# A change to a kernel

A Trainium2 kernel in raw Bass. Each change is traced through the code before it is run; then its result is given, and at the end why.

## The inputs

From the reference program:

~~~python
D_MODEL = 1024
BATCH = 1
SEQ = 1024
DEPTH = 2
DEC_BATCH = 8
DEC_SEQ = 1
PAST_LEN = 256
PAGE_SIZE = 128
N_A_LAYERS = DEPTH // 2
N_B_LAYERS = DEPTH - N_A_LAYERS
HG_HEADS = 8
HG_DK = D_MODEL // HG_HEADS
HG_DV = D_MODEL // HG_HEADS
CHUNK = 64
DA_HEADS = 4
DA_HEAD_DIM = D_MODEL // (2 * DA_HEADS)
Q_BLOCK = 128
N_BUCKETS = 32
MAX_DISTANCE = 128
D_FF = ((-(-8 * D_MODEL // 3)) + 255) // 256 * 256
EPS = 1e-6
kernel_name = 'yoco_hgrn2_diffattn_decode_step'
_drawn_inputs = setup_inputs
def setup_inputs(seed: int = 0) -> dict:
    key = jax.random.key(seed)
    ks = jax.random.split(key, 26)
    n_pages = PAST_LEN // PAGE_SIZE
    n_used = DEC_BATCH * n_pages
    n_pool = n_used + max(1, n_used // 4)
    f32 = jnp.float32
    def nrm(k, shape, scale):
        return jax.random.normal(k, shape, f32) * scale
    def gain(k, shape):
        return 1.0 + 0.02 * jax.random.normal(k, shape, f32)
    kv_shape = (n_pool, PAGE_SIZE, DA_HEADS, 2 * DA_HEAD_DIM)
    page_table = jax.random.permutation(ks[5], n_pool)[:n_used].reshape(DEC_BATCH, n_pages).astype(jnp.int32)
    return {
        'x_prompt': nrm(ks[0], (BATCH, SEQ, D_MODEL), 1.0),
        'x_sample': nrm(ks[1], (DEC_BATCH, DEC_SEQ, D_MODEL), 1.0),
        'cache_k': nrm(ks[2], kv_shape, 1.0),
        'cache_v': nrm(ks[3], kv_shape, 1.0),
        'state_hgrn': nrm(ks[4], (N_A_LAYERS, DEC_BATCH, HG_HEADS, HG_DK, HG_DV), 0.3),
        'page_table': page_table,
        'w_in_a': nrm(ks[6], (N_A_LAYERS, D_MODEL, 4 * D_MODEL), D_MODEL ** -0.5),
        'lower_bound': nrm(ks[7], (N_A_LAYERS + 1, D_MODEL), 0.1),
        'gnorm_a': gain(ks[8], (N_A_LAYERS, D_MODEL)),
        'w_out_a': nrm(ks[9], (N_A_LAYERS, D_MODEL, D_MODEL), D_MODEL ** -0.5),
        'w_q_b': nrm(ks[10], (N_B_LAYERS, D_MODEL, D_MODEL), D_MODEL ** -0.5),
        'lambda_q1': nrm(ks[11], (N_B_LAYERS, DA_HEAD_DIM), 0.1),
        'lambda_k1': nrm(ks[12], (N_B_LAYERS, DA_HEAD_DIM), 0.1),
        'lambda_q2': nrm(ks[13], (N_B_LAYERS, DA_HEAD_DIM), 0.1),
        'lambda_k2': nrm(ks[14], (N_B_LAYERS, DA_HEAD_DIM), 0.1),
        'subln_b': gain(ks[15], (N_B_LAYERS, 2 * DA_HEAD_DIM)),
        'w_out_b': nrm(ks[16], (N_B_LAYERS, D_MODEL, D_MODEL), D_MODEL ** -0.5),
        'kv_norm': gain(ks[17], (D_MODEL,)),
        'w_kv': nrm(ks[18], (D_MODEL, 2 * D_MODEL), D_MODEL ** -0.5),
        'rel_bias': nrm(ks[19], (N_BUCKETS, DA_HEADS), 0.5),
        'norm_mix': gain(ks[20], (DEPTH, D_MODEL)),
        'norm_ffn': gain(ks[21], (DEPTH, D_MODEL)),
        'w_gate_up': nrm(ks[22], (DEPTH, D_MODEL, 2 * D_FF), D_MODEL ** -0.5),
        'w_down': nrm(ks[23], (DEPTH, D_FF, D_MODEL), D_FF ** -0.5),
        'norm_final': gain(ks[24], (D_MODEL,)),
    }
def setup_inputs(seed=0):
    import zlib
    import numpy as np
    out = dict(_drawn_inputs(seed))
    spreads = {}
    factors = {'gnorm_a': 4.17,
     'lambda_q2': 64.0,
     'lambda_k2': 29.721,
     'subln_b': 28.805,
     'kv_norm': 2.875,
     'norm_ffn': 2.76,
     'norm_final': 7.886,
     'lambda_q1': 2.81}
    for name, (base, spread) in spreads.items():
        noise = np.random.default_rng([zlib.crc32(name.encode()), seed]).standard_normal(out[name].shape)
        drawn = base * np.exp(spread * noise) if base else spread * noise
        out[name] = __import__('jax').numpy.asarray(drawn.astype(out[name].dtype))
    for name, factor in factors.items():
        out[name] = (out[name] * factor).astype(out[name].dtype)
    return out
~~~

## The kernel

This version passes the check below. Parts that the changes do not touch are left out, as marked.

~~~python
import math
from contextlib import ExitStack
import numpy as np
import concourse.bass as bass
from concourse import mybir
F32 = mybir.dt.float32
F32R = mybir.dt.float32r
BF16 = mybir.dt.bfloat16
I32 = mybir.dt.int32
U16 = mybir.dt.uint16
ALU = mybir.AluOpType
ACT = mybir.ActivationFunctionType
AX = mybir.AxisListType.X
P = 128
D = 1024
C = D // P
SEQ = 1024
NB = SEQ // P
DEC = 8
T = SEQ + DEC
# ... lines 21 to 51 left out
def build(nc, i, o):
    ctx = ExitStack()
    with ctx:
# ... lines 55 to 65 left out
        xh_at = cursor[0]
        XH = place("act_hi", [P, C, T], F32R)
        xl_at = cursor[0]
        XL = place("act_lo", [P, C, T], F32R)
        XH32 = at("act_hi_scratch", [P, C, T], F32, xh_at)
        XL32 = at("act_whole", [P, C, T], F32, xl_at)
        WST = place("w_stage", [P, SLAB])
        w_slots_at = cursor[0]
        WH = [place(f"w_hi{s}", [P, SLAB], F32R) for s in range(2)]
        WL = [place(f"w_lo{s}", [P, SLAB], F32R) for s in range(2)]
        rs_at = cursor[0]
        RS = place("rstd", [P, T])
        ident = place("ident", [P, P])
        ones = place("ones", [P, P])
        pick = place("pick", [P, 16])
        CT = place("vectors", [P, 80])
        lbv = place("lower_bound_cols", [P, C])
        oml = place("one_minus_lb", [P, C])
        tmp8 = place("tmp8", [P, 3 * C])
        lam = place("lam", [P, 8])
        epst = place("eps_col", [P, 1])
        lnt = place("ln_table", [P, 1])
        c31 = place("far_bias", [P, AH])
        stat = place("stats", [P, 2, 8])
        s0e = place("eps_s0_squared", [P, AH, NB])
        ms = place("mean_square", [P, NB])
        rfac = place("row_factor", [P, NB])
        frs = place("final_rstd", [P, NB + 1])
        KS = place("k_sample", [P, C, DEC])
        VSF = place("v_sample", [P, C, DEC])
        QS = place("q_sample", [P, C, DEC])
        PT = place("page_ids", [1, DEC * NPG], I32)
        arena = (cursor[0] + 63) // 64 * 64
        assert arena + 65536 <= nc.sbuf_usable_end, (arena, nc.sbuf_usable_end)
        PS = ctx.enter_context(nc.psum_tensor("ps", [P, 8, 512], F32))
        x_spill = nc.dram_tensor("x_spill", (P, C * T), F32, kind="Internal").ap()
        o_spill = nc.dram_tensor("o_spill", (P, C * T), F32, kind="Internal").ap()
        q_rows = nc.dram_tensor("q_sample_rows", (DEC, D), F32, kind="Internal").ap()
        dist_rows = nc.dram_tensor("dist_rows", (AH, 384), F32, kind="Internal").ap()
        IO_BEFORE = (NB + 1, 0)
        def sem(name):
            return ctx.enter_context(nc.semaphore(name))
        w_hi = sem("w_hi")
        w_scaled = sem("w_scaled")
        w_split = sem("w_split")
# ... lines 111 to 117 stand in the diff
        whole_ready = sem("whole_ready")
        norm_sq = sem("norm_sq")
        hi_ready = sem("hi_ready")
        x_spilled = sem("x_spilled")
        norm_acc = sem("norm_acc")
        proj_full = sem("proj_full")
        proj_free = sem("proj_free")
        ffn_down_full = sem("ffn_down_full")
        ffn_silu = sem("ffn_silu")
        ffn_prod = sem("ffn_prod")
        ffn_gu_full = sem("ffn_gu_full")
        ffn_h_ready = sem("ffn_h_ready")
        ffn_down_free = sem("ffn_down_free")
        ffn_hh = sem("ffn_hh")
        hg_free = sem("hg_free")
        hg_full = sem("hg_full")
        hg_f_ready = sem("hg_f_ready")
        hg_k_ready = sem("hg_k_ready")
        hg_diag_full = sem("hg_diag_full")
        hg_qp_ready = sem("hg_qp_ready")
        hg_tot = sem("hg_tot")
        hg_p_full = sem("hg_p_full")
        hg_spread_done = sem("hg_spread_done")
        hg_s_ready = sem("hg_s_ready")
        hg_vt_full = sem("hg_vt_full")
        hg_vt_ready = sem("hg_vt_ready")
        hg_kst_full = sem("hg_kst_full")
        hg_kst_ready = sem("hg_kst_ready")
        hg_kv_full = sem("hg_kv_full")
        hg_state_ready = sem("hg_state_ready")
        hg_state_out = sem("hg_state_out")
        hg_o_full = sem("hg_o_full")
        hg_o_copied = sem("hg_o_copied")
        hg_vb_full = sem("hg_vb_full")
        s0_in = sem("s0_in")
        hg_s0f = sem("hg_s0f")
        hg_s1_ready = sem("hg_s1_ready")
        s1_out = sem("s1_out")
        hg_os_full = sem("hg_os_full")
        hg_os_copied = sem("hg_os_copied")
        hg_osq = sem("hg_osq")
        hg_on_full = sem("hg_on_full")
        hg_oln = sem("hg_oln")
        hg_ors = sem("hg_ors")
        hg_on = sem("hg_on")
# ... lines 163 to 234 left out
        xs_in = sem("xs_in")
# ... lines 236 to 238 left out
        vec_full = sem("vec_full")
        lam_full = sem("lam_full")
        ys_full = sem("ys_full")
        vec_ready = sem("vec_ready")
        vec_exp = sem("vec_exp")
        vec_step = sem("vec_step")
        chunk_in = [sem(f"chunk_in{c}") for c in range(C)]
        io_full = [sem(f"io_full{s}") for s in range(2)]
        io_copied = [sem(f"io_copied{s}") for s in range(2)]
# ... lines 248 to 269 left out
        xs = part("x_stage", [P, NB, D])
        xss = part("x_stage_sample", [DEC, D])
# ... lines 272 to 365 left out
        LAST_ROWS_A = [(), (), (0,), (2,), (4,), (6,), (), ()]
        LAST_ROWS_B = [(), (), (1,), (3,), (5,), (7,), (), ()]
        SCORES_MID = {1: 0, 3: 3, 5: 6}
        SCORES_END = {1: 1, 2: 2, 3: 4, 4: 5, 5: 7}
        LAST = (AH - 1) * NB
        EARLY_ROWS = 6
        FILL_A = [(4,), (6,), (8,), (10,), (11,), (12,), (13,), (15,)]
        FILL_B = [(5,), (7,), (9,), (), (), (), (14,), ()]
        WOB_TILES = ([(s, 2 * s + m, t) for s in range(4) for m in range(2) for t in range(2)]
                     + [(s, (2 * s + m) % C, 2) for s in range(2, 6) for m in range(2)])
        def rows_a(h, n):
            return () if h == 0 else (LAST_ROWS_A if h == AH - 1 else ROWS_A)[n]
        def rows_b(h, n):
            return () if h == 0 else (LAST_ROWS_B if h == AH - 1 else ROWS_B)[n]
        def fills(table, h, n):
            return [12 * h + r for r in table[n] if 12 * h + r < 12 * AH]
        def block_span(b):
            return slice(b * P, T if b == NB - 1 else (b + 1) * P)
        @block.sync
        def _(sp):
            def slab(n, parts):
                sp.wait_ge(w_split, n + OPENED)
                for dst, src in parts:
                    sp.dma_start(dst, src).then_inc(w_staged, 16)
            st8 = WST[:].rearrange("p (k m n) -> p k m n", k=C, m=2)
            w_in = i["w_in_a"][0].rearrange("(k p) n -> p k n", p=P)
            wd_st = WST[:].rearrange("p (k n) -> p k n", k=2)
            def square(n0, count, wmat, start=0):
                src = wmat.rearrange("(k p) n -> p k n", p=P)
                st = WST[:].rearrange("p (k n) -> p k n", k=C)
                with sp.Fori(start, count) as j:
                    slab(j + n0, [(st[:, 4 * u:4 * u + 4, :], src[:, 4 * u:4 * u + 4, bass.ds(j * 256, 256)])
                                  for u in range(2)])
            def ffn(n0, l):
                gu = i["w_gate_up"][l].rearrange("(k p) n -> p k n", p=P)
                dn = i["w_down"][l].rearrange("(j k p) n -> j p k n", k=2, p=P)
                def gate_up(n, c):
                    slab(n, [(st8[:, :, u, :], gu[:, :, bass.ds(c * P + u * DFF, P)]) for u in range(2)])
                def down(n, j):
                    slab(n, [(wd_st[:, u:u + 1, :], dn[bass.ds(j, 1), :, u:u + 1, :].squeeze(0))
                             for u in range(2)])
                gate_up(n0, 0)
                gate_up(n0 + 1, 1)
                with sp.Fori(0, NPAIR - 1) as j:
                    gate_up(j * 3 + n0 + 2, j * 2 + 2)
                    gate_up(j * 3 + n0 + 3, j * 2 + 3)
# ... lines 412 to 420 stand in the diff
                                     for u in range(2)])
            def out_early(n0, wmat, start, count):
                src = wmat.rearrange("(k p) n -> p k n", p=P)
                st = WST[:].rearrange("p (k n) -> p k n", k=C)
                with sp.Fori(start, count) as j:
                    slab(j + n0, [(st[:, 3 * u:3 * u + 3, :], src[:, 3 * u:3 * u + 3, bass.ds(j * 256, 256)])
                                  for u in range(2)])
            def out_late(n, wmat):
                src = wmat.rearrange("(k p) n -> p k n", p=P)
                slab(n, [(wd_st[:, u:u + 1, :], src[:, EARLY + u:EARLY + u + 1, :]) for u in range(2)])
            out_early(S_WOA, i["w_out_a"][0], 0, 4)
            out_late(S_WOA + 4, i["w_out_a"][0])
            ffn(S_F0, 0)
            square(S_Q, 4, i["w_q_b"][0])
            w_kv = i["w_kv"].rearrange("(k p) n -> p k n", p=P)
            w_out_b = i["w_out_b"][0].rearrange("(k p) n -> p k n", p=P)
            st = WST[:].rearrange("p (k n) -> p k n", k=C)
            def columns(n, src, c0):
                slab(n, [(st[:, 4 * u:4 * u + 4, :], src[:, 4 * u:4 * u + 4, c0:c0 + 256]) for u in range(2)])
            for h in range(AH):
                columns(S_KV + 2 * h, w_kv, 256 * h)
                columns(S_KV + 2 * h + 1, w_kv, D + 256 * h)
            columns(S_WOB, w_out_b, 0)
            kc = i["cache_k"].rearrange("n t h d -> n t (h d)")
            vc = i["cache_v"].rearrange("n t h d -> n t (h d)")
            def page(cache, dst, signal, b, g):
                pid = sp.value_load(PT[0:1, 2 * b + g:2 * b + g + 1], min_val=0, max_val=i["cache_k"].shape[0] - 1)
                sp.dma_start(dst[:], cache[bass.ds(pid, 1)].squeeze(0)).then_inc(signal, 16)
            def query(b):
                sp.dma_start(QBC[b % 2][:], bass.AP(q_rows.tensor, b * D, [[0, P], [1, D]])).then_inc(dq_in[b % 2], 16)
            def v_pages(b):
                for g in range(NPG):
                    page(vc, VPG[b % 4][g], v_page_in[b % 4], b, g)
            sp.wait_ge(pt_in, 16)
            sp.wait_ge(dq_stored, 16)
            sp.wait_ge(at_av_full, 3 * NB + OPENED)
            sp.wait_ge(v_out[0], 16 * 12)
            sp.wait_ge(kv_turned, 36)
            query(0)
            for b in range(DEC):
                if b:
                    sp.wait_ge(pg_scored, b + OPENED)
                page(kc, KPG[0], k_page_in, b, 0)
                if b:
                    sp.wait_ge(d_halves, b)
# ... lines 466 to 471 left out
            sp.wait_ge(at_av_full, AH * NB + OPENED)
            sp.wait_ge(v_out[1], 16 * 12)
            v_pages(0)
            v_pages(1)
            sp.wait_ge(pg_scored, DEC + OPENED)
            sp.wait_ge(d_halves, DEC)
# ... lines 478 to 480 left out
            for b in range(4, DEC):
                sp.wait_ge(pv_full, b - 3)
# ... lines 483 to 487 left out
            for b in range(NB):
                sp.wait_ge(io_copied[0], IO_BEFORE[0] + b + 1)
                sp.wait_ge(io_copied[1], IO_BEFORE[1] + b + 1)
                sp.dma_start(y_rows[b], YT[b][:]).then_inc(y_out[b % 2], 16)
            sp.wait_ge(io_copied[0], IO_BEFORE[0] + NB + 1)
            sp.dma_start(o["y_sample"].rearrange("b a d -> (b a) d"), YS[:]).then_inc(y_out[0], 16)
            sp.wait_ge(y_out[0], 16 * (NB // 2 + 1))
            sp.wait_ge(y_out[1], 16 * NB // 2)
        @block.gpsimd
        def _(pool):
# ... lines 498 to 504 left out
            step(g.memset(ident[:], 0.0))
            step(g.affine_select(out=ident[:], in_=ident[:], compare_op=ALU.not_equal, fill=1.0, base=0,
                                 pattern=[[-1, P]], channel_multiplier=1))
            step(g.memset(ones[:], 1.0))
# ... lines 509 to 524 left out
            def split(n, cols=SLAB, gain=None):
# ... lines 526 to 544 left out
                for part in parts:
                    last = g.tensor_tensor(hi[:, part], WST[:, part], ones[:, 0:1].to_broadcast([P, quarter]), ALU.mult)
# ... lines 547 to 573 left out
        def _(pe):
# ... lines 575 to 587 left out
            def norm_sum(ph):
                pe.wait_ge(norm_acc, (nth(ph) + 1) * (C - 1))
                pe.matmul(PS[:, 6, :], ones[:], RS[:, 0:512], start=True, stop=True)
                pe.matmul(PS[:, 7, :], ones[:], RS[:, 512:SEQ], start=True, stop=True).then_inc(late_ss_full, 1)
            def norm_sum_sample(ph):
                pe.wait_ge(late_ln, 2 * LATE.index(ph) + 1)
                pe.matmul(PS[:, 6, 0:DEC], ones[:], RS[:, SEQ:T], start=True, stop=True).then_inc(late_ss_full, 1)
# ... lines 595 to 633 left out
                            if m == 0 and t == 0:
                                pe.wait_ge(ffn_down_full, downs * 24 + F * 12 + OPENED)
                                retire(ffn_gu_full, c * 6 + F * 6)
                def down(p, par, slot, n, before):
                    pe.wait_ge(w_split, n + 1 + OPENED)
                    pe.wait_ge(ffn_h_ready, p * 6 + (F * 3 + 6))
                    wh = WH[slot][:].rearrange("p (k n) -> p k n", k=2)
                    wl = WL[slot][:].rearrange("p (k n) -> p k n", k=2)
                    for m in range(C):
                        for t in range(NT):
                            q = 3 * m + t
                            pe.wait_ge(ffn_down_free, p * 24 + (F * 12 + q + 1))
                            for k in range(2):
                                last = split_product(PS[:, 6 + q % 2, 0:TS], wh[:, k, m * P:(m + 1) * P],
                                                     wl[:, k, m * P:(m + 1) * P], HH[par][:, k, tile(t)],
                                                     HL[par][:, k, tile(t)], k == 0, k == 1)
                            last.then_inc(ffn_down_full, 1)
                            if q == 0:
                                retire(*before)
                gate_up(0, n0 % 2, n0, 0, first=True)
                gate_up(1, (n0 + 1) % 2, n0 + 1, 0)
                for j in range((NPAIR - 1) // 2):
                    for u in range(2):
                        n = n0 + 2 + 3 * u
                        gate_up(j * 4 + 2 * u + 2, n % 2, j * 6 + n, j * 2 + u)
                        gate_up(j * 4 + 2 * u + 3, (n + 1) % 2, j * 6 + n + 1, j * 2 + u)
                        down(j * 2 + u, u, (n + 2) % 2, j * 6 + n + 2,
                             (ffn_gu_full, j * 24 + (F * 6 + 12 * u + 24)))
                down(NPAIR - 1, (NPAIR - 1) % 2, (n0 + 3 * NPAIR - 1) % 2, n0 + 3 * NPAIR - 1,
                     (ffn_down_full, F * 12 + 24 * (NPAIR - 1) + OPENED))
            pe.sem_inc(ffn_down_free, 2)
            pe.sem_inc(proj_free, 6)
            pe.sem_inc(w_used, 1)
            pe.wait_ge(consts, 1)
            for b in range(NB):
                pe.wait_ge(chunk_in[b], 16)
                if b > 2:
                    pe.wait_ge(io_copied[0], b - 2)
                for c in range(C):
                    last = pe.transpose(PS[:, 2 * (b % 3) + c // 4, c % 4 * P:(c % 4 + 1) * P], xs[:, b, c * P:(c + 1) * P], ident[:])
                last.then_inc(io_full[0], 1)
            pe.wait_ge(vec_in, 16 * 11)
            pe.transpose(PS[:, 7, 0:78], RS[0:78, 0:P], ident[0:78, 0:78]).then_inc(vec_full, 1)
            pe.wait_ge(xs_in, 16)
            pe.wait_ge(io_copied[0], 6)
# ... lines 679 to 692 stand in the diff
                pe.wait_ge(hg_free, idx + 1)
                group(s, m, t, t).then_inc(hg_full, 1)
                if m == 0 and t == 0:
                    retire(hg_full, idx)
            def hg_part(h, q):
                s, m, t = q // 6, q // 3 % 2, q % 3
                hg_group(h * 2 + s, s, m, t, h * 12 + q)
            def hg_norm(h):
                pe.wait_ge(hg_osq, h + 1)
                pe.wait_ge(hg_state_ready, (h + 1) * NB)
                for t in range(NT):
                    last = pe.matmul(PS[:, 5 + t, 0:TS], ones[:], RS[:, tile(t)], start=True, stop=True)
                last.then_inc(hg_on_full, 1)
            def hg_turn_v(h):
                pe.wait_ge(hg_free, h * 12 + 15)
                pe.wait_ge(hg_state_ready, h * NB)
                pe.wait_ge(hg_oln, h)
                for b in range(NB):
                    last = pe.transpose(PS[:, 5 + b // 4, (b % 4) * P:(b % 4 + 1) * P], V[:, b * P:(b + 1) * P], ident[:])
                    if b % 4 == 3:
                        last.then_inc(hg_vt_full, 1)
            def hg_diagonal(h):
                pe.wait_ge(hg_free, h * 12 + 6)
                pe.wait_ge(hg_k_ready, h + 1)
                pe.wait_ge(hg_o_copied, h * 2)
                for c in range(NB):
                    cs = slice(c * P, (c + 1) * P)
                    last = pe.matmul(PS[:, 3 + c // 4, (c % 4) * P:(c % 4 + 1) * P], K[h % 2][:, cs], Q[h % 2][:, cs],
                                     start=True, stop=True)
                last.then_inc(hg_diag_full, 1)
            def hg_level(h, l):
                half = LEVELS[l] // 2
                if l:
                    pe.wait_ge(hg_spread_done, h * NL + l)
                else:
                    pe.wait_ge(hg_qp_ready, h + 1)
                pe.wait_ge(hg_s_ready, h * (NL + 1) + max(l, 1))
                q = Q[h % 2][:, 0:SEQ].rearrange("p (c n u m) -> p c n u m", c=NB, u=2, m=half)
                for c in range(NB):
                    last = pe.matmul(PS[:, 3 + l % 2, c * 64:(c + 1) * 64], K[h % 2][:, c * P:(c + 1) * P], q[:, c, :, 1, :],
                                     start=True, stop=True)
                last.then_inc(hg_p_full, 1)
            def hg_spread_v(h):
                pe.wait_ge(hg_vt_ready, h * 2 + 2)
                for b in range(DEC):
                    last = pe.matmul(PS[:, 5 + b // 4, (b % 4) * P:(b % 4 + 1) * P],
                                     V[:, SEQ + b:SEQ + b + 1].to_broadcast([P, P]), ident[:], start=True, stop=True)
                last.then_inc(hg_vb_full, 1)
            def hg_turn_k(h):
                pe.wait_ge(hg_spread_done, (h + 1) * NL)
                pe.wait_ge(hg_s1_ready, (h + 1) * DEC)
                for c in range(NB):
                    last = pe.transpose(PS[:, 5 + c // 4, (c % 4) * P:(c % 4 + 1) * P], K[h % 2][:, c * P:(c + 1) * P], ident[:])
# ... lines 746 to 894 left out
            def kv_turn(g):
# ... lines 896 to 903 left out
                for b in range(3 if t < 2 else 2):
                    src = KTB[h % 2][:, u, (3 * t + b) * P:(3 * t + b + 1) * P] if u < 2 else VF[u - 2][:, b * P:(b + 1) * P]
                    last = pe.transpose(PS[:, 2, b * P:(b + 1) * P], src, ident[:])
# ... lines 907 to 926 left out
            def at_turn_weights(i):
# ... lines 928 to 930 left out
                for j in range(n + 1):
                    last = pe.transpose(PS[:, 3 + j // 4, (j % 4) * P:(j % 4 + 1) * P], PB[:, 2 * (i % 2), j * P:(j + 1) * P], ident[:])
# ... lines 933 to 941 left out
            def at_turn_rows(i, bank=2, before=0, at=0):
# ... lines 943 to 946 left out
                for c in range(2):
                    last = pe.transpose(PS[:, bank, at + c * P:at + (c + 1) * P], QA[:, 2 * h + c, n * P:(n + 1) * P], ident[:])
# ... lines 949 to 954 left out
            for m in range(C):
                last = pe.transpose(PS[0:DEC, 5 + m // 4, (m % 4) * P:(m % 4 + 1) * P], QS[:, m, :], ident[:])
# ... lines 957 to 988 left out
            def d_logits():
                pe.wait_ge(pg_scored, DEC + OPENED)
                pe.wait_ge(d_halves, DEC)
                for g in range(NPG):
                    pe.transpose(PS[0:64, 3, g * P:(g + 1) * P], STS[:, g, :], ident[:])
                pe.wait_ge(d_dve, D_DVE["prod"])
                pe.matmul(PS[0:64, 3, PAST:PAST + 1], DPR[:], ones[:, 0:1], start=True, stop=True).then_inc(d_pe, 1)
# ... lines 996 to 998 left out
            def d_turn_weights():
                pe.wait_ge(d_dve, D_DVE["weights"])
                for g in range(NPG):
                    pe.transpose(PS[:, 5, g * 64:(g + 1) * 64], DLG[:, g * P:(g + 1) * P], ident[0:64, 0:64])
                pe.wait_ge(d_dve, D_DVE["diag"])
                pe.matmul(PS[:, 6, 0:64], ones[0:64, :], DDG[:], start=True, stop=True).then_inc(d_pe, 1)
            def d_new_rows(s):
# ... lines 1006 to 1008 left out
                for m in range(C):
                    last = pe.transpose(PS[0:DEC, 5 + m // 4, (m % 4) * P:(m % 4 + 1) * P], (KS, VSF)[s][:, m, :], ident[:])
# ... lines 1011 to 1017 left out
            def d_turn_values():
                pe.wait_ge(d_act, D_ACT["rows"])
                for m in range(C):
                    last = pe.transpose(PS[:, 7, m * DEC:(m + 1) * DEC], OR[:, m * P:(m + 1) * P], ident[0:DEC, 0:DEC])
                last.then_inc(d_pe, 1)
            def d_sums():
                pe.wait_ge(d_act, D_ACT["sq"])
                pe.matmul(PS[:, 3, 0:64], ones[:], DSQ[:].rearrange("p c b -> p (c b)"), start=True,
# ... lines 1026 to 1057 left out
                elif w == 5:
                    d_new_rows(1)
                if 3 <= w <= 10:
                    d_value(w - 3)
                elif w == 11:
                    d_turn_values()
                    pe.wait_ge(pv_full, DEC)
                    pe.sem_inc(w_used, 2)
                elif w == 12:
                    d_sums()
            ffn("f1", S_F1)
            def fin_turn(b):
                for u in range(2):
                    if b >= 2:
                        pe.wait_ge(io_copied[u], IO_BEFORE[u] + b - 1)
                    for c in range(4):
                        last = pe.transpose(PS[:, 4 + 2 * u + b % 2, c * P:(c + 1) * P],
                                            XL32[:, 4 * u + c, b * P:(b + 1) * P], ident[:])
                    last.then_inc(io_full[u], 1)
            pe.wait_ge(norm_acc, (nth("fin") + 1) * (C - 1) - 1)
            pe.wait_ge(norm_sq, 4 * C)
            for b in range(NB + 1):
                dst, span = PS[0:P if b < NB else DEC, 3, b:b + 1], slice(b * P, min(T, (b + 1) * P))
                pe.matmul(dst, RS[:, span], ones[:, 0:1], start=True, stop=False)
                last = pe.matmul(dst, SQ[:, (C - 1) % SQN, span], ones[:, 0:1], start=False, stop=True)
            last.then_inc(fin_ss_full, 1)
            pe.wait_ge(fin_ready, C)
            for b in range(NB):
                fin_turn(b)
            for u in range(2):
                for c in range(4):
                    last = pe.transpose(PS[0:DEC, u, c * P:(c + 1) * P], XL32[:, 4 * u + c, SEQ:T], ident[:])
            last.then_inc(ys_full, 1)
        @block.scalar
        def _(act):
            a = nc.scalar
            for signal in (at_at, at_o, hg_state_out):
                act.sem_inc(signal, 1)
            rows = [("norm_mix", 0, 16), ("norm_ffn", 16, 16), ("kv_norm", 32, 8), ("norm_final", 40, 8),
                    ("gnorm_a", 48, 8), ("lower_bound", 56, 16), ("subln_b", 72, 2), ("lambda_q1", 74, 1),
                    ("lambda_k1", 75, 1), ("lambda_q2", 76, 1), ("lambda_k2", 77, 1)]
            for name, r, n in rows:
                src = bass.AP(i[name].tensor, 0, [[P, n], [1, P]])
                act.dma_start(RS[r:r + n, 0:P], src).then_inc(vec_in, 16)
            act.dma_start(PT[:], bass.AP(i["page_table"].tensor, 0, [[DEC * NPG, 1], [1, DEC * NPG]])).then_inc(pt_in, 16)
# ... lines 1103 to 1119 stand in the diff
            act.wait_ge(lam_full, 1)
            a.activation(lam[:, 0:2], PS[:, 5, 0:2], ACT.Exp).then_inc(vec_exp, 1)
            def late_norm(ph):
                a.activation(lnt[:], epst[:], ACT.Ln)
                act.wait_ge(late_ss_full, 2 * LATE.index(ph) + 1)
                a.activation(RS[:, 0:SEQ], PS[:, 6:8, :].rearrange("p u n -> p (u n)"), ACT.Ln, bias=epst[:],
                             scale=1.0 / D).then_inc(late_ln, 1)
                act.wait_ge(late_ss_full, 2 * LATE.index(ph) + 2)
                a.activation(RS[:, SEQ:T], PS[:, 6, 0:DEC], ACT.Ln, bias=epst[:], scale=1.0 / D).then_inc(late_ln, 1)
                act.wait_ge(late_ln, 2 * LATE.index(ph) + 2)
                a.activation(RS[:], RS[:], ACT.Exp, scale=-0.5).then_inc(late_rs, 1)
            def square(ph, m):
                if m >= SQN:
                    act.wait_ge(norm_acc, nth(ph) * (C - 1) + 1)
                a.activation(SQ[:, m % SQN, :], X[:, m, :], ACT.Square).then_inc(norm_sq, 1)
            def finish_projection(ph, norm_ph, gain):
                for m in range(C):
                    act.wait_ge(proj_free, m * 3 + (groups_before(ph) + 9))
                    if m >= EARLY:
                        act.wait_ge(proj_full, groups_before(ph) + 24 + OPENED)
                    a.activation(XH[:, m, :], X[:, m, :], ACT.Copy, scale=vec(gain)[:, m:m + 1]).then_inc(hi_ready, 1)
                    square(norm_ph, m)
            def finish_last():
                for m in range(C):
                    act.wait_ge(ffn_down_free, m * 3 + (2 * NPAIR * 12 + 24 * (NPAIR - 1) + 5))
                    square("fin", m)
                    a.activation(XL32[:, m, :], X[:, m, :], ACT.Copy, scale=vec(G_FIN)[:, m:m + 1]).then_inc(fin_ready, 1)
            def finish_first():
                for m in range(C):
                    act.wait_ge(ffn_down_free, m * 3 + (24 * (NPAIR - 1) + 5))
                    act.dma_start(x_spill[:, m * T:(m + 1) * T], X[:, m, :]).then_inc(x_spilled, 16)
                    a.copy(XH[:, m, :], X[:, m, :]).then_inc(hi_ready, 1)
                    square("kv", m)
            def split_hi(ph):
                for c in range(C):
                    act.wait_ge(whole_ready, whole_before(ph) + c + 1)
                    a.copy(XH[:, c, :], XL32[:, c, :]).then_inc(hi_ready, 1)
            split_hi("mix0")
            act.wait_ge(consts, 2)
            act.wait_ge(lb_ready, 1)
            state_in = i["state_hgrn"][0].rearrange("b h k v -> h k b v")
            state_out = o["new_state_sample"][0].rearrange("b h k v -> h k b v")
            def hg_evacuate(h, q):
                r, t = q // 3, q % 3
                if t == 0:
# ... lines 1165 to 1175 left out
                dst, func = ((Q[h % 2], ACT.Silu), (G[h % 2], ACT.Silu), (F, ACT.Sigmoid), (V, ACT.Copy))[r]
                act.wait_ge(hg_full, h * 12 + q + 1)
                a.activation(dst[:, tile(t)], PS[:, t, 0:TS], func).then_inc(hg_free, 1)
            def hg_gates(h):
                act.wait_ge(hg_free, h * 12 + 12)
                a.activation(F[:], F[:], ACT.Identity, scale=oml[:, h:h + 1], bias=lbv[:, h:h + 1]).then_inc(hg_f_ready, 1)
# ... lines 1182 to 1185 left out
                a.activation(K[h % 2][:], F[:], ACT.Identity, scale=-1.0, bias=ones[:, 0:1]).then_inc(hg_k_ready, 1)
            rs3 = RS[:].rearrange("p (t n) -> p t n", t=NT)
            def hg_rstd(h):
                act.wait_ge(hg_on_full, h + 1)
                a.activation(rs3, PS[:, 5:8, 0:TS], ACT.Ln, bias=epst[:], scale=1.0 / P).then_inc(hg_oln, 1)
                act.wait_ge(hg_oln, h + 1)
                a.activation(RS[:], RS[:], ACT.Exp, scale=-0.5).then_inc(hg_ors, 1)
# ... lines 1193 to 1197 left out
            def hg_head(h, more):
                if not more:
                    act.wait_ge(hg_o_out, 16 * EARLY)
                    for c in range(EARLY):
                        act.dma_start(XL32[:, c, :], o_spill[:, c * T:(c + 1) * T]).then_inc(chunk_in[c], 16)
# ... lines 1203 to 1219 left out
                if not more:
                    for c in range(EARLY):
                        act.wait_ge(chunk_in[c], 32)
                        woa_hi(c, XL32[:, c, :])
                    act.wait_ge(hg_o_out, 16 * (EARLY + 1))
                    act.dma_start(XL32[:, EARLY, :], o_spill[:, EARLY * T:(EARLY + 1) * T]).then_inc(chunk_in[EARLY], 16)
# ... lines 1226 to 1256 left out
            act.wait_ge(chunk_in[EARLY], 32)
            woa_hi(EARLY, XL32[:, EARLY, :])
# ... lines 1259 to 1338 left out
            def at_square(i):
# ... lines 1340 to 1342 left out
                a.activation(OSQ[:].rearrange("p (c n) -> p c n", c=2), QA[:, 2 * h:2 * h + 2, n * P:(n + 1) * P], ACT.Square,
                             scale=1.0 / 16, accum_out=ms[:, n:n + 1]).then_inc(at_ms, 1)
            def at_factor(k, cols=slice(0, NB)):
# ... lines 1346 to 1348 left out
                a.activation(rfac[:, cols], rfac[:, cols], ACT.Exp, scale=-0.5).then_inc(at_rstd, 1)
            def at_gain(i, bank=2, turned=0, at=0):
                h, n = i // NB, i % NB
                act.wait_ge(at_ot_turned, max(i + 1, turned) + OPENED)
                for c in range(2):
                    last = a.activation(QA[:, 2 * h + c, n * P:(n + 1) * P], PS[:, bank, at + c * P:at + (c + 1) * P],
                                        ACT.Copy, scale=lam[:, 4 + c:5 + c])
# ... lines 1356 to 1359 left out
            def x_reload(c):
# ... lines 1361 to 1363 left out
                act.dma_start(X[:, c, :], x_spill[:, c * T:(c + 1) * T]).then_inc(chunk_in[c], 16)
            def d_half(b):
                act.wait_ge(d_products, b + 1)
                for m in range(C):
                    r = m % 2 * 32 + m // 2 * DEC + b
                    last = a.activation(KPG[1][:, m * P:(m + 1) * P], KPG[1][:, m * P:(m + 1) * P], ACT.Copy, accum_out=STS[:, 1, r:r + 1])
# ... lines 1370 to 1442 left out
            a.activation(DRS[:], DRS[:], ACT.Ln, bias=epst[:], scale=1.0 / 256).then_inc(d_act, 1)
            act.wait_ge(d_act, D_ACT["rstd"])
            a.activation(DRS[:], DRS[:], ACT.Exp, scale=-0.5).then_inc(d_act, 1)
# ... lines 1446 to 1453 left out
                if j > 3:
                    act.wait_ge(norm_acc, nth("ffn1") * (C - 1) + j - 3)
                dst = SQF[:, (j - 1) % 3, :] if j else PS[:, 6:8, :].rearrange("p u n -> p (u n)")
                a.activation(dst, X[:, (j + 4) % C, 0:SEQ], ACT.Square).then_inc(norm_sq, 1)
            a.activation(SQS[:], X[:, :, SEQ:T], ACT.Square).then_inc(d_act, 1)
            for m in range(C):
                a.activation(XH[:, m, :], X[:, m, :], ACT.Copy, scale=vec(G_FFN1)[:, m:m + 1]).then_inc(hi_ready, 1)
            late_norm("ffn1")
            ffn("f1")
            finish_last()
            a.activation(lnt[:], epst[:], ACT.Ln)
            act.wait_ge(fin_ss_full, 1)
            a.activation(frs[:, 0:NB], PS[:, 3, 0:NB], ACT.Ln, bias=epst[:], scale=1.0 / D)
            a.activation(frs[0:DEC, NB:NB + 1], PS[0:DEC, 3, NB:NB + 1], ACT.Ln, bias=epst[0:DEC, :], scale=1.0 / D).then_inc(fin_ln, 1)
            act.wait_ge(fin_ln, 1)
            a.activation(frs[:, 0:NB], frs[:, 0:NB], ACT.Exp, scale=-0.5)
            a.activation(frs[0:DEC, NB:NB + 1], frs[0:DEC, NB:NB + 1], ACT.Exp, scale=-0.5).then_inc(fin_rs, 1)
            act.wait_ge(fin_rs, 1)
            for b in range(NB):
                act.wait_ge(io_full[0], IO_BEFORE[0] + b + 1)
                a.activation(YT[b][:, 0:512], PS[:, 4 + b % 2, :], ACT.Copy, scale=frs[:, b:b + 1]).then_inc(io_copied[0], 1)
            act.wait_ge(ys_full, 1)
            a.activation(YS[:], PS[0:DEC, 0:2, :].rearrange("p u n -> p (u n)"), ACT.Copy, scale=frs[0:DEC, NB:NB + 1]).then_inc(io_copied[0], 1)
        @block.vector
        def _(dve):
            v = nc.vector
            for signal in (at_logits, at_ot, pg_scored):
                dve.sem_inc(signal, 1)
            k = [0]
            def step(ins):
                k[0] += 1
                ins.then_inc(vec_step, 1)
                dve.wait_ge(vec_step, k[0])
            for b in range(NB):
                dve.wait_ge(io_full[0], b + 1)
                pair = 2 * (b % 3)
                v.tensor_copy(X[:, :, b * P:(b + 1) * P],
                              PS[:, pair:pair + 2, :].rearrange("p u (c n) -> p (u c) n", n=P)).then_inc(io_copied[0], 1)
            dve.wait_ge(vec_full, 1)
            step(v.tensor_copy(CT[:, 0:78], PS[:, 7, 0:78]))
            v.tensor_tensor(lam[:, 6:7], CT[:, 74:75], CT[:, 75:76], ALU.mult)
            v.tensor_tensor(lam[:, 7:8], CT[:, 76:77], CT[:, 77:78], ALU.mult).then_inc(vec_ready, 1)
            step(v.tensor_scalar(lam[:, 4:6], CT[:, SUBLN:SUBLN + 2], 1.0 - LAM_INIT, None, ALU.mult))
            step(v.tensor_tensor(tmp8[:, 8:16], vec(LB0), vec(LB1), ALU.max))
            v.tensor_tensor(tmp8[:, 0:8], vec(LB0), tmp8[:, 8:16], ALU.subtract)
# ... lines 1499 to 1508 stand in the diff
            step(v.tensor_tensor(XL32[:, :, SEQ:T], XL32[:, :, SEQ:T], PS[:, 4, 0:DEC].unsqueeze(1).to_broadcast([P, C, DEC]),
                                 ALU.mult))
            factor = PS[:, 6:8, :].rearrange("p u n -> p (u n)")
            def mix_rest(c):
                dve.wait_ge(hi_ready, c + 1)
                v.tensor_tensor(XL[:, c, :], XL32[:, c, :], XH[:, c, :], ALU.subtract).then_inc(operand_split, 1)
            for c in range(C):
                v.scalar_tensor_tensor(out=XL32[:, c, 0:SEQ], in0=factor, scalar=vec(G_MIX0)[:, c:c + 1], in1=X[:, c, 0:SEQ],
                                       op0=ALU.mult, op1=ALU.mult).then_inc(whole_ready, 1)
                if c:
                    mix_rest(c - 1)
            mix_rest(C - 1)
            dve.wait_ge(vec_exp, 1)
            step(v.tensor_tensor(tmp8[:, 8:16], tmp8[:, 0:8], tmp8[:, 16:24], ALU.add))
            step(v.reciprocal(tmp8[:, 8:16], tmp8[:, 8:16]))
            step(v.tensor_tensor(lbv[:], tmp8[:, 0:8], tmp8[:, 8:16], ALU.mult))
            v.tensor_scalar(oml[:], lbv[:], -1.0, 1.0, ALU.mult, ALU.add).then_inc(lb_ready, 1)
            dve.wait_ge(vec_exp, 2)
            step(v.tensor_tensor(lam[:, 2:3], lam[:, 0:1], lam[:, 1:2], ALU.subtract))
            step(v.tensor_scalar(lam[:, 3:4], lam[:, 2:3], -1.0, -LAM_INIT, ALU.mult, ALU.add))
            dve.wait_ge(consts, 2)
            def sum_square(ph, c):
                dve.wait_ge(norm_sq, nth(ph) * C + c + 1)
                if nth(ph) or c > 1:
                    dve.wait_ge(norm_acc, nth(ph) * (C - 1) + c - 1)
                v.tensor_tensor(RS[:], SQ[:, 0, :] if c == 1 else RS[:], SQ[:, c % SQN, :], ALU.add).then_inc(norm_acc, 1)
            def out_rest(ph, c, src):
                dve.wait_ge(hi_ready, hi_before(ph) + c + 1)
                v.tensor_tensor(XL[:, c, :], src, XH[:, c, :], ALU.subtract).then_inc(operand_split, 1)
            def out_add(first, count, full, free):
                for g in range(first, first + count):
                    m, t = g // 3, g % 3
                    dve.wait_ge(full, g + 1)
                    v.tensor_tensor(X[:, m, tile(t)], X[:, m, tile(t)], PS[:, t, 0:TS], ALU.add).then_inc(free, 1)
            def operand_rest(norm_ph, gain, m):
                dve.wait_ge(hi_ready, hi_before(norm_ph) + m + 1)
                v.scalar_tensor_tensor(out=XL[:, m, :], in0=X[:, m, :], scalar=vec(gain)[:, m:m + 1], in1=XH[:, m, :],
                                       op0=ALU.mult, op1=ALU.subtract).then_inc(operand_split, 1)
            def finish_projection(ph, norm_ph, gain):
                base = groups_before(ph)
                for m in range(C):
                    for t in range(NT):
                        q = NT * m + t
                        dve.wait_ge(proj_full, base + q + 1 + OPENED)
                        v.tensor_tensor(X[:, m, tile(t)], X[:, m, tile(t)], PS[:, q % 6, 0:TS], ALU.add).then_inc(proj_free, 1)
# ... lines 1554 to 1614 left out
            def hg_head(h, last=False):
# ... lines 1616 to 1622 left out
                for l in range(NL):
# ... lines 1624 to 1629 left out
                    if last and l < 3:
                        for c in (2 * l, 2 * l + 1):
                            woa_rest(c, XL32[:, c, :])
# ... lines 1633 to 1645 left out
            woa_rest(EARLY, XL32[:, EARLY, :])
# ... lines 1647 to 1754 left out
            def at_weights(i):
# ... lines 1756 to 1762 left out
                v.tensor_scalar(st[:, 5:6], st[:, 4:5], st[:, 2 + e0:3 + e0], lam[:, 3:4], ALU.mult, ALU.mult).then_inc(at_small, 1)
# ... lines 1764 to 1783 left out
            def d_prepare():
# ... lines 1785 to 1790 left out
                step(v.tensor_copy(DST[32:64, 3:4], lam[32:64, 3:4]))
# ... lines 1792 to 1857 left out
            def wob_add(w):
# ... lines 1859 to 1861 left out
                dve.wait_ge(chunk_in[m], 48 if m < C - 1 else 32)
# ... lines 1863 to 1874 left out
            v.tensor_scalar(DDG[:], ident[0:64, 0:64], DLG[:, PAST:PAST + 1], None, ALU.mult).then_inc(d_dve, 1)
# ... lines 1876 to 1902 left out
            for c in range(2):
                last = v.scalar_tensor_tensor(out=rows(DG[:], c), in0=rows(DO[:], c), scalar=lam[:, 4 + c:5 + c],
# ... lines 1905 to 1927 left out
            for b in range(NB):
                dve.wait_ge(io_full[1], IO_BEFORE[1] + b + 1)
                v.tensor_scalar(YT[b][:, 512:1024], PS[:, 6 + b % 2, :], frs[:, b:b + 1], None, ALU.mult).then_inc(io_copied[1], 1)
_INS = ["x_prompt", "x_sample", "cache_k", "cache_v", "state_hgrn", "page_table", "w_in_a", "lower_bound",
# ... lines 1932 to 1953 left out
~~~

## The check

Each version is built for the chip and then run in the instruction-level simulator with its race detector on. The run must end, and the outputs must be finite and agree with the reference within bounds. A version can fail by a data race, a semaphore race, a deadlock, NaN or inf, wrong values, a read of memory that it has not written, or a refusal by the build. The simulator fills memory that was never written with NaN and refuses most reads of bytes that still belong to an earlier tile.

## Change 1, to the kernel above

~~~diff
--- before.py
+++ after.py
@@ -111,7 +111,6 @@
         w_staged = sem("w_staged")
         w_used = sem("w_used")
         x_squared = sem("x_squared")
-        x_diag = sem("x_diag")
         lb_ready = sem("lb_ready")
         norm_ss_full = sem("norm_ss_full")
         operand_split = sem("operand_split")
@@ -412,9 +411,10 @@
                     down(j * 3 + n0 + 4, j)
                 down(n0 + 3 * NPAIR - 1, NPAIR - 1)
             x_rows = i["x_prompt"].rearrange("a (b p) d -> (a b) p d", p=P)
-            for b in range(NB):
+            sp.dma_start(xs[:, 0, :], x_rows[0]).then_inc(chunk_in[0], 16)
+            sp.dma_start(xss[:], i["x_sample"].rearrange("b a d -> (b a) d")).then_inc(xs_in, 16)
+            for b in range(1, NB):
                 sp.dma_start(xs[:, b, :], x_rows[b]).then_inc(chunk_in[b], 16)
-            sp.dma_start(xss[:], i["x_sample"].rearrange("b a d -> (b a) d")).then_inc(xs_in, 16)
             with sp.Fori(0, HEADS) as h:
                 for s in range(2):
                     slab(h * 2 + s, [(st8[:, :, u, :], w_in[:, :, bass.ds(h * P + IN_ORDER[2 * s + u] * D, P)])
@@ -679,14 +679,14 @@
             for c in range(C):
                 last = pe.transpose(PS[:, 4, c * DEC:(c + 1) * DEC], xss[:, c * P:(c + 1) * P], ident[0:DEC, 0:DEC])
             last.then_inc(io_full[0], 1)
+            for b in range(NB):
+                pe.wait_ge(x_squared, NB + 4 + b)
+                pe.matmul(PS[:, 6 + b // 4, b % 4 * P:(b % 4 + 1) * P], ones[:], XL32[:, C - 1, b * P:(b + 1) * P],
+                          start=True, stop=True)
+            pe.wait_ge(x_squared, 2 * NB + 4)
+            pe.matmul(PS[:, 4, 0:DEC], ones[0:DEC, :], XL32[0:DEC, C - 1, SEQ:T], start=True, stop=True).then_inc(norm_ss_full, 1)
             pe.wait_ge(vec_ready, 1)
             pe.matmul(PS[:, 5, 0:2], ones[:], lam[:, 6:8], start=True, stop=True).then_inc(lam_full, 1)
-            for b in range(NB):
-                pe.wait_ge(x_diag, b + 1)
-                pe.matmul(PS[:, 6 + b // 4, b % 4 * P:(b % 4 + 1) * P], ones[:], XL32[:, C - 1, b * P:(b + 1) * P],
-                          start=True, stop=True)
-            pe.wait_ge(x_diag, NB + 1)
-            pe.matmul(PS[:, 4, 0:DEC], ones[0:DEC, :], XL32[0:DEC, C - 1, SEQ:T], start=True, stop=True).then_inc(norm_ss_full, 1)
             pe.wait_ge(consts, 2)
             def hg_group(n_slab, s, m, t, idx):
                 pe.wait_ge(w_split, n_slab + 1 + OPENED)
@@ -1103,17 +1103,25 @@
             act.dma_start(c31[:], bass.AP(i["rel_bias"].tensor, (NBUCKET - 1) * AH, [[0, P], [1, AH]])).then_inc(c31_in, 16)
             act.wait_ge(consts, 1)
             a.activation(lnt[:], epst[:], ACT.Ln)
-            for b in range(NB):
+            def square_rows(b):
                 act.wait_ge(chunk_in[b], 16)
                 a.activation(XH32[:, b, 0:SEQ], xs[:, b, :], ACT.Square, accum_out=frs[:, b:b + 1]).then_inc(x_squared, 1)
+            square_rows(0)
+            square_rows(1)
             act.wait_ge(xs_in, 16)
             a.activation(XL32[0:DEC, 0, 0:SEQ], xss[:], ACT.Square, accum_out=frs[0:DEC, NB:NB + 1]).then_inc(x_squared, 1)
+            for b in range(2, NB):
+                square_rows(b)
             act.wait_ge(x_squared, NB + 1)
             a.activation(frs[:, 0:NB], frs[:, 0:NB], ACT.Ln, bias=epst[:], scale=1.0 / D)
             a.activation(frs[0:DEC, NB:NB + 1], frs[0:DEC, NB:NB + 1], ACT.Ln, bias=epst[0:DEC, :], scale=1.0 / D).then_inc(x_squared, 1)
             act.wait_ge(x_squared, NB + 2)
             a.activation(frs[:, 0:NB], frs[:, 0:NB], ACT.Exp, scale=-0.5)
             a.activation(frs[0:DEC, NB:NB + 1], frs[0:DEC, NB:NB + 1], ACT.Exp, scale=-0.5).then_inc(x_squared, 1)
+            act.wait_ge(x_squared, NB + 3)
+            for b in range(NB):
+                a.activation(XL32[:, C - 1, b * P:(b + 1) * P], ident[:], ACT.Copy, scale=frs[:, b:b + 1]).then_inc(x_squared, 1)
+            a.activation(XL32[0:DEC, C - 1, SEQ:T], ident[0:DEC, 0:DEC], ACT.Copy, scale=frs[0:DEC, NB:NB + 1]).then_inc(x_squared, 1)
             act.wait_ge(vec_ready, 2)
             a.activation(tmp8[:, 0:8], tmp8[:, 0:8], ACT.Exp)
             a.activation(tmp8[:, 16:24], tmp8[:, 16:24], ACT.Exp).then_inc(vec_exp, 1)
@@ -1499,10 +1507,6 @@
             v.tensor_tensor(tmp8[:, 16:24], vec(LB1), tmp8[:, 8:16], ALU.subtract).then_inc(vec_ready, 1)
             dve.wait_ge(io_full[0], NB + 1)
             v.tensor_copy(X[:, :, SEQ:T], PS[:, 4, 0:64].rearrange("p (c n) -> p c n", c=C)).then_inc(io_copied[0], 1)
-            dve.wait_ge(x_squared, NB + 3)
-            for b in range(NB):
-                v.tensor_scalar(XL32[:, C - 1, b * P:(b + 1) * P], ident[:], frs[:, b:b + 1], None, ALU.mult).then_inc(x_diag, 1)
-            v.tensor_scalar(XL32[0:DEC, C - 1, SEQ:T], ident[0:DEC, 0:DEC], frs[0:DEC, NB:NB + 1], None, ALU.mult).then_inc(x_diag, 1)
             dve.wait_ge(io_copied[0], NB + 1)
             dve.wait_ge(norm_ss_full, 1)
             step(v.tensor_tensor(XL32[:, :, SEQ:T], X[:, :, SEQ:T], vec(G_MIX0).unsqueeze(2).to_broadcast([P, C, DEC]), ALU.mult))
~~~

### Trace

1. The diff, hunk by hunk:
 - Semaphores: `x_diag` is removed.
 - Sync: the `xss` load moves from after `xs` block 7 to after block 0. It still signals `xs_in`, and the blocks still signal `chunk_in[b]`.
 - PE: the eight `ones` matmuls into banks 6 and 7 and the sample matmul into `PS[:, 4, 0:DEC]` now wait on `x_squared` at NB+4+b and 2*NB+4. They also move ahead of `pe.wait_ge(vec_ready, 1)` and the bank 5 `lam_full` matmul.
 - ACT: the sample square moves to after rows 0 and 1. Nine new Copy activations write the diagonals into `XL32[:, C-1, ...]` and increment `x_squared`.
 - DVE: the wait `x_squared >= NB+3` and the nine diagonal writes go.

2. Sync loads. Each load keeps its own destination and semaphore. `xs_in` gets 16 once and `chunk_in[0..7]` get 16 each. Both PE and ACT wait for 16 before reading, so the new issue order changes no count.

3. ACT counts. `square_rows(0)` and `square_rows(1)` give 2, the sample gives 3, and rows 2 to 7 give 9 = NB+1. The Ln pair gives 10 and the Exp pair gives 11 = NB+3. The wait for NB+3 stands before the first diagonal, so `frs` is complete when read as a scale. The diagonals give 12, 13, ..., 19 and the sample diagonal gives 20. PE waits for 12 at b = 0, 16 at b = 4, 19 at b = 7, then 20 = 2*8+4. All increments come from one engine, whose queue is strict FIFO by the Trainium skill's TensorE page. No count is short, and no other engine's increment can meet these waits.

4. New ACT operands. `ident` is [128,128] fp32 in SBUF, and its scale `frs[:, b:b+1]` is a per-partition column, which ScalarE accepts. The sample form uses partitions 0 to 7 on every operand. `ident` comes from gpsimd, and ACT has already passed `act.wait_ge(consts, 1)`. The lines that raise `consts` are left out, but PE uses `ident` after the same threshold.

5. Does anything else touch `XL32` chunk 7 at that time? ACT's earlier sample square writes chunk 0 only. DVE's next `XL32` writes, both the sample columns and the `whole_ready` loop, follow `dve.wait_ge(norm_ss_full, 1)`. That increment is on the last PE matmul, and matmuls complete in program order, so all nine reads of chunk 7 are done. This place closes.

6. Now the PSUM destinations. Which banks are still to be read by DVE when PE reaches the moved matmuls?
 - x transposes: b uses banks `2*(b%3)` and the next one. b = 5 uses 4 and 5, b = 6 uses 0 and 1, b = 7 uses 2 and 3.
 - `pe.transpose(PS[:, 7, 0:78], ...)` signals `vec_full`. DVE reads it in `step(v.tensor_copy(CT[:, 0:78], PS[:, 7, 0:78]))`.
 - The sample transposes write `PS[:, 4, 0:64]` after `pe.wait_ge(io_copied[0], 6)`. DVE reads them in `v.tensor_copy(X[:, :, SEQ:T], PS[:, 4, 0:64]...)`.

7. Bank 7. At b = 4 the matmul writes `PS[:, 7, 0:128]`, over the 78 columns that DVE copies into `CT`. PE's waits after the vector transpose are `xs_in`, `io_copied[0] >= 6` and `x_squared >= 12..16`. `io_copied[0] >= 6` is met by x block copies 0 to 5, while the `CT` copy stands after copy 7 in DVE's stream. Could `x_squared` carry the order through ACT? Up to the diagonals ACT waits on `consts`, `chunk_in[b]`, `xs_in` and its own `x_squared`. None of these is raised by DVE. `act.wait_ge(vec_ready, 2)` comes only after the diagonals. The old code had two orderings here: `vec_ready >= 1`, incremented after the `CT` step, and `x_diag`, incremented later by DVE. Both are now gone from before this write. The `CT` read and the bank 7 write are therefore unordered.

8. Bank 4. The sample matmul writes `PS[:, 4, 0:8]` after `x_squared >= 20`. DVE's copy of `PS[:, 4, 0:64]` waits for `io_full[0] >= 9` and raises `io_copied[0]` to 9. PE never waits for 9: its last `io_copied[0]` wait here is 6. In the old code the DVE diagonals followed this copy in DVE's queue, so `x_diag >= 9` implied the copy was done. With ACT producing them, nothing does. This is a second unordered pair on the same bytes. If the matmul lands first, X chunk 0's sample columns hold row factors.

9. Does the later `dve.wait_ge(io_copied[0], NB + 1)` help? It orders DVE after its own copy and does not hold PE. `norm_ss_full` points from PE to DVE, also the wrong direction for protecting the copy.

10. Banks 5 and 6. Bank 6 has no earlier tenant among the printed prologue lines. Bank 5 was last written for b = 5, whose copy `io_copied[0] >= 6` covers, and the `lam` matmul still waits for `vec_ready >= 1`. Both close.

11. Hang check. PE waits on ACT's `x_squared`, and ACT waits on nothing from PE before its diagonals. DVE waits for `norm_ss_full` only after raising `vec_ready` to 2. No cycle forms.

12. Weighing. Counts, operands and the `XL32` hand-over hold. The faults are the missing DVE to PE orderings: the bank 7 write against the `CT` read, and the bank 4 write against the sample copy. The Trainium skill's PSUM page also makes a TensorE write beside a VectorE read of one bank and quadrant a collision, whichever columns are used. The missing order exists on every schedule, while wrong values depend on timing. The forecast is that the race detector reports a PSUM race between PE and DVE, on bank 7 or bank 4.

Verdict before the run: it fails with a data race (chance of passing: 4 in 100).

### Result

The version failed with a data race.

~~~text
PsumBankConflict: PSUM bank conflict (core 0): PE WRITE(ps) and the earlier DVE READ(ps) both use PSUM bank 7, partitions 0-31, and nothing orders them: the earlier instruction is DVE instruction #9 and engine PE is only synchronized with DVE instructions through #6.
Prior Instruction I-23238 : DVE TensorCopy wait:S[vec_full]>=1 out=[dt.float32@vectors_63_set:[[80, 128], [1, 78]]] in=[dt.float32@ps_set+3584:[[4096, 128], [1, 78]]]  update:S[vec_step]++1
Current Instruction I-2401 :  PE Matmult wait:S[x_squared]>=16 out=[dt.float32@ps_set+3584:[[4096, 128], [1, 128]]] in=[dt.float32@act_whole_53_set+7736:[[8256, 128], [1, 128]], dt.float32@ones_61_set:[[128, 128], [1, 128]]] start_tensor_calc=True stop_tensor_calc=True tile_size=(128, 128) tile_position=(0, 0) 
~~~

## Trying a fix

Step 7 found this: the PE write waiting for x_squared>=16 is the b = 4 matmul into bank 7, and DVE #9 is the CT copy. PE knows DVE only through #6, its sixth block copy. Step 8's bank 4 pair needs the same DVE-to-PE order.

~~~diff
--- before.py
+++ after.py
@@ -681,4 +681,6 @@
             last.then_inc(io_full[0], 1)
             for b in range(NB):
+                if b == 4:
+                    pe.wait_ge(io_copied[0], NB + 1)
                 pe.wait_ge(x_squared, NB + 4 + b)
                 pe.matmul(PS[:, 6 + b // 4, b % 4 * P:(b % 4 + 1) * P], ones[:], XL32[:, C - 1, b * P:(b + 1) * P],
~~~

DVE raises io_copied[0] to 9 at the sample copy, which follows the CT copy in its queue. The wait at b = 4 therefore closes bank 7 and also bank 4 before the sample matmul. Its ninth increment needs only PE transposes already issued, so no cycle forms. The remaining risk is a left-out user of x_squared or of the order that x_diag used to give. That risk is small. Chance of passing: 91 in 100.

The patched version passed the check.

The run confirms that the one wait at b = 4 closes both pairs for the check; the patched version was not run on a chip. It cures the fault and keeps the whole change. It gives up an overlap: the matmuls for b = 4 to 7 now also wait for the sample copy, which only the sample matmul needs. The forecast's remark on users of `x_squared` and of the old order concerned left-out lines.

## Why change 1 failed

The deciding rule is the Trainium skill's PSUM page: a TensorE write and a VectorE read of one bank and quadrant must be ordered, or they can collide, which raises an error and spoils data. A chip is exposed to that harm, though whether its timing hits it is not run. Before the change `vec_ready` protected bank 7, and `x_diag`, raised later by DVE, protected both banks.

The trace in hindsight. The forecast was right, and step 7 decided it. Its claim that DVE raises none of the semaphores ACT waits on leans on left-out lines for `consts`; the message bears out the missing order. Step 4 likewise leaves `consts` open, and the patched version supports it in the simulator only. Step 8's bank 4 fault was not reached in the failing run. Its reasoning holds: 6 is below the 9 that DVE's sample copy raises, and the patched version orders that pair too, though no run tested it alone.

To carry over. When a producer moves from one engine to another, list what the old engine's semaphore also implied about its earlier reads and writes, and check that each of those orders that is still needed is given some other way. In PSUM, a TensorE write must still be ordered, directly or through other engines, against a VectorE access of the same bank and quadrant.
